# A change to a kernel

A Trainium2 kernel in raw Bass. Each change is traced through the code before it is run; then its result is given, and at the end why.

## The inputs

From the reference program:

~~~python
D_MODEL = 1024
BATCH = 1
SEQ = 256
DEPTH = 1
DEC_BATCH = 8
DEC_SEQ = 1
PAST_LEN = 1024
PAGE_SIZE = 128
POOL_WINDOWS = (2, 4, 8, 16)
N_POOL_GROUPS = len(POOL_WINDOWS)
POOL_GROUP_DIM = D_MODEL // 8
D_POOL = N_POOL_GROUPS * POOL_GROUP_DIM
POOL_STATE_LEN = max(POOL_WINDOWS) - 1
HEAD_DIM = 64
N_HEADS = D_MODEL // 128
D_ATT = N_HEADS * HEAD_DIM
Q_BLOCK = 128
FORGET_BIAS_INIT = 3.0
N_BRANCHES = 2
D_IN = D_POOL + 3 * D_ATT + N_HEADS + N_BRANCHES * D_MODEL
N_EXPERT_GROUPS = 4
EXPERTS_PER_GROUP = 8
N_EXPERTS = N_EXPERT_GROUPS * EXPERTS_PER_GROUP
TOP_K_IN_GROUP = 2
D_EXPERT = D_MODEL // 2
RMS_EPS = 1e-6
kernel_name = 'hybrid_pool_fox_hmoe_step'
~~~

The reference program's inputs, by name, type and shape:

~~~text
x_prompt: float32 [1, 256, 1024]
x_sample: float32 [8, 1, 1024]
cache_k: float32 [1, 80, 128, 8, 64]
cache_v: float32 [1, 80, 128, 8, 64]
cache_logf: float32 [1, 80, 128, 8]
state_pool: float32 [1, 8, 15, 512]
page_table: int32 [8, 8]
norm_mix: float32 [1, 1024]
w_in: float32 [1, 1024, 4104]
b_forget: float32 [1, 8]
w_pool: float32 [1, 4, 128, 128]
pool_scale: float32 [1, 512]
w_up_pool: float32 [1, 512, 1024]
w_up_att: float32 [1, 512, 1024]
w_out: float32 [1, 1024, 1024]
norm_ffn: float32 [1, 1024]
w_router_group: float32 [1, 1024, 4]
b_router_group: float32 [1, 4]
w_router_expert: float32 [1, 4, 1024, 8]
b_router_expert: float32 [1, 4, 8]
w_gate: float32 [1, 32, 1024, 512]
w_up: float32 [1, 32, 1024, 512]
w_down: float32 [1, 32, 512, 1024]
norm_final: float32 [1024]
~~~

## The kernel

This version passes the check below. Parts that the changes do not touch are left out, as marked.

~~~python
import numpy as np
import concourse.bass as bass
from concourse import mybir
from contextlib import ExitStack
F32 = mybir.dt.float32
I32 = mybir.dt.int32
ALU = mybir.AluOpType
ACT = mybir.ActivationFunctionType
AX = mybir.AxisListType
P = 128
D = 1024
DK = D // P
SEQ = 256
PB = SEQ // P
NS = 8
TOK = SEQ + NS
TPAD = SEQ + 32
HEADS, HD = 8, 64
DC = HEADS * HD
CC = DC // P
PAGES, ROWS = 8, 128
NPHYS = 80
WINDOWS = (2, 4, 8, 16)
PLEN = 15
GROUPS, PER_GROUP = 4, 8
EXPERTS = GROUPS * PER_GROUP
FE = 512
FC = FE // P
EPS = 1e-6
QSCALE = HD ** -0.5
BIG = 1e30
C_U, C_Q, C_K, C_V = 0, 1, 2, 3
W_FORGET = 4 * DC
W_GATE = W_FORGET + HEADS
NT = 2 * DK
GPS = DC // P
CAP = 32
RANKS = 288
MAXOVER = 2 * TOK // CAP
NONE = 65536
SLOT = 4096
NSLOT = 9
FRONT = 6
# ... lines 44 to 49 left out
    before = ((t + P - s) < w)[:, :PLEN] / w
# ... lines 51 to 57 left out
def constants():
# ... lines 59 to 74 left out
    late = {
        "later": (s > t),
        "earlier": (s < t),
        "ones": np.ones((P, P)),
        "mask": mask,
        "other": other,
        "valid": valid,
        "first": np.tile(np.arange(EXPERTS, 0, -1.0), (P, 1)),
        "expert": np.tile(np.arange(EXPERTS) * 1.0, (P, 1)),
        "block": np.tile(np.arange(1, 9) * float(CAP), (P, 1)),
        "group": (p // 32)[:, None] * 1.0,
        "part": p[:, None] * 1.0,
    }
    bands = [band(w) for w in WINDOWS]
    pool = {name: np.concatenate([b[i] for b in bands], 1)
            for i, name in enumerate(("first", "full", "before", "state", "mine"))}
    token = (np.arange(3)[None, :, None] * P + p[:, None, None]) + np.zeros((1, 1, 2))
    pay = np.stack([token, 2 * token + np.arange(2)[None, None, :]], -1)
    return early, late, pool, pay.reshape(P, 12).astype(np.int32)
def columns(parts):
    at, out = 0, {}
    for name, a in parts.items():
        out[name] = (at, at + a.shape[1])
        at += a.shape[1]
    return out, at
def build(nc, t):
    early, late, poolc, _ = constants()
    (ce, ne), (cl, nl), (cp, np_) = columns(early), columns(late), columns(poolc)
    ctx = ExitStack()
    with ctx:
        def sb(name, shape, dt=F32):
            return ctx.enter_context(nc.sbuf_tensor(name, shape, dt))
        def sem(name):
            return ctx.enter_context(nc.semaphore(name))
        ring = sb("ring", [P, NSLOT * SLOT + P])
        slot = [ring[:, n * SLOT:(n + 1) * SLOT] for n in range(NSLOT)]
        tok = slot[6].rearrange("p (b c n) -> p b c n", b=PB, c=4)
        qT = slot[7][:, 0:1024].rearrange("p (c n) -> p c n", c=CC)
        kT = slot[7][:, 1024:2048].rearrange("p (c n) -> p c n", c=CC)
        attT = slot[7][:, 2048:2048 + CC * TOK].rearrange("p (c n) -> p c n", c=CC)
        end8 = ring[:, 8 * SLOT:]
        h = end8[:, 0:3 * D].rearrange("p (b n) -> p b n", b=3)
        lfp = end8[:, 3 * D:4 * D]
        lfT = end8[:, 3 * D:3 * D + 512]
        lfC = end8[:, 3 * D + 512:4 * D]
        gates = end8[:, 0:NT * TOK].rearrange("p (n t) -> p n t", n=NT)
        yload = ring[:, 6 * SLOT:9 * SLOT].rearrange("p (b c n) -> p b c n", b=6, c=2)[:, 0:3]
        x = sb("x", [P, 3, D])
        hT = sb("hT", [P, DK, TPAD])
        cea = sb("cea", [P, ne])
        cla = sb("cla", [P, nl])
        E = {n: cea[:, a:b] for n, (a, b) in ce.items()}
        L = {n: cla[:, a:b] for n, (a, b) in cl.items()}
        ident = E["ident"]
        nmix = sb("nmix", [P, DK])
        nffn = sb("nffn", [P, DK])
        pay = sb("pay", [P, 12], I32)
        wf = sb("wf", [P, DK, HEADS])
        wre = sb("wre", [P, GROUPS, DK * PER_GROUP])
        wrg = sb("wrg", [P, DK * GROUPS])
        wr = sb("wr", [P, DK, EXPERTS + GROUPS])
        br = sb("br", [EXPERTS + GROUPS, 1])
        bf = sb("bf", [HEADS, 1])
        pscale = sb("pscale", [P, CC])
        ptab = sb("ptab", [1, NS * PAGES], I32)
        pidx = sb("pidx", [NS * PAGES, 1], I32)
        part = sb("part", [P, DC])
        stat = sb("stat", [P, 32])
        hmax, hsum, hinv = stat[:, 0:2], stat[:, 2:4], stat[:, 4:6]
        nmax, rden, dsc = stat[0:NS, 6:7], stat[0:NS, 7:8], stat[:, 8:16]
        rowsq = sb("rowsq", [P, 3, 1])
        root = sb("root", [P, 3, 1])
        rowt = sb("rowt", [P, 3, 1])
        NFRONT = 7850
        front = sb("front", [P, NFRONT])
        at = [0]
        def carve(n, base=None):
            if base is not None:
                at[0] = base
            at[0] += n
            assert at[0] <= NFRONT, at[0]
            return front[:, at[0] - n:at[0]]
        samp = carve(4 * DC, 0).rearrange("p (c n) -> p c n", c=4)
        qb = carve(DC)
        biasd = carve(DC)
        pooledT = carve(2 * TOK).rearrange("p (i n) -> p i n", i=2)
        mixedT = carve(CC * TOK).rearrange("p (c n) -> p c n", c=CC)
        probs_all = carve(9 * P)
        probs = probs_all[:, 0:6 * P].rearrange("p (i n) -> p i n", i=2)
        probsT = probs_all[:, 6 * P:]
        cpa = end8[:, 0:np_]
        state = end8[:, np_:np_ + DC]
        wpool = end8[:, np_ + DC:np_ + DC + CC * P].rearrange("p (g n) -> p g n", g=CC)
        C = {n: cpa[:, a:b].rearrange("p (g n) -> p g n", g=CC) for n, (a, b) in cp.items()}
        lfd = carve(DC)
        f_ln = lfd[0:HEADS, 0:TOK]
        lf8 = carve(TOK)[0:HEADS]
        cneg = carve(SEQ)[0:HEADS]
        f_z, f_e, f_w, f_min = (probs_all[0:HEADS, i * TOK:(i + 1) * TOK] for i in range(4))
        cq = carve(PB * HEADS).rearrange("p (b n) -> p b n", b=PB)
        lft = carve(3 * HEADS).rearrange("p (b n) -> p b n", b=3)
        snew = carve(NS * HEADS).rearrange("p (b n) -> p b n", b=NS)
        sc = carve(9 * HEADS).rearrange("p (j n) -> p j n", j=9)
        pex = carve(9 * 32).rearrange("p (j n) -> p j n", j=9)
        m1 = carve(HEADS)
        psm = carve(HEADS)
        dg = carve(HEADS)[0:HEADS]
        mk = carve(DC)
        sqout = mixedT.rearrange("p c n -> p (c n)")[:, 0:D]
        xg = carve(256, 0)
        xgT = carve(256).rearrange("p (c g s) -> p c g s", c=2, g=4)
        gu = carve(256)
        sg = carve(P).rearrange("p (c g s) -> p c g s", c=2, g=2)
        hE = carve(P).rearrange("p (c g s) -> p c g s", c=2, g=2)
        ysb = carve(256)
        normf = carve(D)
        lgT = carve(3 * P)
        lg = carve(3 * 36).rearrange("p (b n) -> p b n", b=3)
        ra = carve(3 * 32).rearrange("p (b n) -> p b n", b=3)
        rb = carve(3 * 32).rearrange("p (b n) -> p b n", b=3)
        em = carve(3 * 32).rearrange("p (b n) -> p b n", b=3)
        e1 = carve(3 * 32).rearrange("p (b n) -> p b n", b=3)
        e2 = carve(3 * 32).rearrange("p (b n) -> p b n", b=3)
        rr = carve(3 * 32).rearrange("p (b n) -> p b n", b=3)
        cs = carve(256)
        over = carve(256)
        ones8 = carve(256)
        sqend = carve(D)
        r_gm, r_m1, r_m2, r_top, r_gs, r_ts, tex = (carve(3).unsqueeze(2) for _ in range(7))
        r_oh, r_t4, gex = (carve(3 * GROUPS).rearrange("p (b n) -> p b n", b=3) for _ in range(3))
        slotpos = carve(6).rearrange("p (b c) -> p b c", b=3)
        lst = carve(1)
        wts = sb("wts", [P, 2, 3])
        posI = sb("posI", [P, 3, 2], I32)
        tabI = sb("tabI", [P, EXPERTS, 2], I32)
        gidx = sb("gidx", [P, 2, EXPERTS], I32)
        otab = sb("otab", [P, 2], I32)
        oidx = sb("oidx", [P, 2], I32)
        icolg = sb("icolg", [P, 1], I32)
        icoly = sb("icoly", [P, 1], I32)
        blkI = sb("blkI", [1, 1 + 2 * MAXOVER], I32)
        none = sb("none", [P, RANKS * EXPERTS * 2 // P], I32)
        bank = [ctx.enter_context(nc.psum_tensor(f"bank{i}", [P, 512], F32)) for i in range(8)]
        BIG0, BIG1, PART, SUM, QB, CHAIN, SCORES, TR = range(8)
        filled = [sem(f"bank{i}_filled") for i in range(8)]
        taken = [sem(f"bank{i}_taken") for i in range(8)]
        hs = nc.dram_tensor("h_scratch", [TOK * 4, 256], F32).ap()
        ys = nc.dram_tensor("y_scratch", [TOK * 2 * 4, 256], F32).ap()
        table = nc.dram_tensor("slot_table", [RANKS * EXPERTS, 2], I32).ap()
        STREAM = [("w", C_Q), ("w", C_K), ("w", C_V), ("K", 0), ("V", 0), ("w", C_U), ("K", 1), ("V", 1), ("g", 0),
                  ("K", 2), ("V", 2), ("g", 1), ("K", 3), ("V", 3), ("g", 2), ("K", 4), ("V", 4), ("g", 3),
                  ("K", 5), ("V", 5), ("K", 6), ("V", 6), ("up", 0), ("K", 7), ("V", 7), ("up", 1), ("out", 0), ("out", 1)]
        where = {item: n % FRONT for n, item in enumerate(STREAM)}
        loaded, slot_count = {}, [0] * NSLOT
        for item in STREAM:
            slot_count[where[item]] += 16 * (PAGES if item[0] in "KV" else 1)
            loaded[item] = slot_count[where[item]]
        SLOT_BASE = list(slot_count)
        PLAN = [("proj", C_Q), ("proj", C_K), ("forget", 0), ("proj", C_V), ("pages", 0)] + [("qk", i) for i in range(4)]
        fill = ([("proj", C_U)] + [("pool", g) for g in range(CC + 1)] + [("gate", n) for n in range(NT)]
                + [("head", n) for n in range(HEADS + 1)] + [("up", n) for n in range(DK)])
        length = {"proj": 16, "pool": 1.5, "gate": 3.7, "head": 3, "up": 2}
        pieces = sorted((2 + 13 * b + d, b, name) for b in range(NS) for name, d in
                        (("dq", 0), ("dmax", 9), ("dshift", 11), ("dpv", 14), ("dsum", 18), ("datt", 20)))
        now = 0
        for step in fill:
            while pieces and pieces[0][0] <= now:
                PLAN.append((pieces[0][2], pieces.pop(0)[1]))
            PLAN.append(step)
            now += length[step[0]]
        PLAN += [(name, b) for _, b, name in pieces]
        PLAN += [("merge", n) for n in range(DK)] + [("out", 0), ("norm", 0), ("route", 0)]
        turn, fills, big = {}, [0] * 8, [0]
        def assign(b, *label):
            if b is None:
                b = (BIG0, BIG1)[big[0] % 2]
                big[0] += 1
            turn[label] = (b, fills[b])
            fills[b] += 1
        TPOSE = [(QB, 2, 0), (BIG0, 0, 0), (BIG1, 0, 1), (SCORES, 1, 0), (TR, 1, 1)]
        for i, (b, _, _) in enumerate(TPOSE):
            assign(b, "hT", 0, i)
        for step, a in PLAN:
            if step == "proj":
                assign(PART, "part", a), assign(SUM, "sum", a), assign(None, "proj", a, 0), assign(None, "proj", a, 1)
            elif step == "forget":
                assign(CHAIN, "forget"), assign(CHAIN, "forgetT")
            elif step == "pages":
                assign(SCORES, "pagesT"), assign(SCORES, "bias")
            elif step == "qk":
                assign(TR, "qk", a)
            elif step == "dq":
                assign(QB, "dq", a)
            elif step in ("dmax", "dshift", "datt"):
                assign(CHAIN, step, a)
            elif step == "dpv":
                assign(PART, "dpv", a), assign(CHAIN, "den", a)
            elif step == "dsum":
                assign(SUM, "dsum", a)
            elif step == "pool":
                if a < CC:
                    assign(None, "pool", a)
                if a:
                    assign(None, "mix", a - 1)
            elif step in ("gate", "up", "merge"):
                assign(None, step, a)
            elif step == "head":
                if a < HEADS:
                    assign(SCORES, "scores", a)
                if a:
                    assign(TR, "pT", a - 1), assign(TR, "pv", a - 1)
            elif step == "out":
                for half in range(2):
                    assign((PART, QB)[half], "opart", half), assign(SUM, "osum", half)
                for i in range(4):
                    assign((BIG0, BIG1, SCORES, TR)[i], "out", i)
            elif step == "norm":
                for i, (b, _, _) in enumerate(TPOSE):
                    assign(b, "hT", 1, i)
            elif step == "route":
                assign(PART, "logits"), assign(SUM, "logitsT"), assign(BIG0, "ranks"), assign(CHAIN, "blocks")
        s_slot = [sem(f"slot{i}_loaded") for i in range(NSLOT)]
        in_xs, in_xp, in_ce, in_cl, in_nm, in_wf, in_ptab, in_pidx, in_pool, in_route, in_nf, in_lfp = (
            sem(n) for n in ("x_sample_in", "x_prompt_in", "early_consts_in", "late_consts_in", "norm_mix_in", "forget_weights_in",
                             "page_table_in", "page_index_in", "pool_weights_in", "router_in", "norm_final_in", "page_forgets_in"))
        out_tok, out_pool, out_y = sem("prompt_rows_written"), sem("outputs_written_by_pool"), sem("y_written")
        l_dve = sem("dve_link")
        s_sq, l_act, s_h, s_pad = sem("rough_roots_ready"), sem("act_link"), sem("rows_normalised"), sem("pads_set")
        s_fz, s_fexp, s_fw, s_fln, s_lf, s_lfd = (sem(n) for n in (
            "forget_logits_ready", "forget_exp", "forget_exp_plus_one", "forget_ln", "log_forget_ready", "page_forgets_summed"))
        s_kused, s_m1, s_dg, s_pex, s_psm, s_rden = (sem(n) for n in (
            "K_slots_used", "page_max_ready", "max_diagonal_ready", "decode_probs_ready", "prob_sums_ready", "inverse_sums_ready"))
        s_kprod = sem("key_products_ready")
        s_rmax, s_exp, s_probs, s_merge = sem("row_max_ready"), sem("prompt_exp_ready"), sem("probs_ready"), sem("branches_merged")
        s_hs, s_gsh, s_gex, s_tsh, s_tex = (sem(n) for n in (
            "h2_written", "group_logits_shifted", "group_exp_ready", "top_logits_shifted", "top_exp_ready"))
        s_rr, s_pos, s_scat, s_tab, s_idx, s_none, s_clear = (sem(n) for n in (
            "routed_ready", "positions_ready", "table_written", "table_read", "indices_ready", "sentinel_made", "table_cleared"))
        s_wr = sem("router_ready")
        s_otab, s_oidx = sem("later_table_read"), sem("later_indices_ready")
        s_lst, s_icg, s_icy = sem("blocks_listed"), sem("gather_index_ready"), sem("scatter_index_ready")
        s_xg, s_xt, s_xgT, s_gu, s_gusb, s_guT, s_sg, s_hE, s_dn, s_ysb, s_yst = (sem(n) for n in (
            "tokens_gathered", "tokens_transposed", "tokensT_ready", "gate_up_in_psum", "gate_up_copied", "gate_up_transposed",
            "silu_ready", "hidden_ready", "down_in_psum", "expert_rows_ready", "expert_rows_scattered"))
        s_yl = [sem(f"expert_rows_loaded{i}") for i in range(3)]
        s_zero, s_x3, s_fin = sem("gather_buffer_zeroed"), sem("residual_added"), sem("final_rows_ready")
        w_in = t["w_in"][0]
        cache = {"K": t["cache_k"][0].rearrange("g r h d -> g r (h d)"), "V": t["cache_v"][0].rearrange("g r h d -> g r (h d)")}
        y_rows = ys.rearrange("(t c q) n -> t c (q n)", c=2, q=4)
        h_rows = hs.rearrange("(t q) n -> t (q n)", q=4)
        ident8 = ident[0:NS, 0:NS]
        ones = L["ones"]
        BLOCKS = ((2, NS), (0, P), (1, P))
        def count_full(*label):
            b, n = turn[label]
            return filled[b], n + 1
        def count_taken(*label):
            b, n = turn[label]
            return taken[b], n + 1
        last_use = {("w", c): ("proj", c, 1) for c in range(4)}
        last_use.update({("g", n): ("gate", GPS * n + GPS - 1) for n in range(4)})
        last_use.update({("V", b): ("dpv", b) for b in range(NS)})
        last_use.update({("up", 0): ("up", DK - 1), ("up", 1): ("merge", DK - 1), ("out", 0): ("out", 2 * PB - 1), ("out", 1): ("out", 2 * PB - 1)})
        def count_used(item):
            return (s_kused, item[1] + 1) if item[0] == "K" else count_full(*last_use[item])
        def wait_loaded(eng, *item):
            eng.wait_ge(s_slot[where[item]], loaded[item])
            return slot[where[item]]
        def load_matrix(eng, e, m, q):
            src = t[("w_gate", "w_up", "w_down")[m]][0, bass.ds(e, 1)]
            if m < 2:
                eng.dma_start(slot[q], src.rearrange("e (p k) f -> p (e k f)", p=P)).then_inc(s_slot[q], 16)
            else:
                eng.dma_start(slot[q].rearrange("p (j n) -> p j n", j=FC), src.rearrange("e (j p) n -> p (e j) n", p=P)).then_inc(s_slot[q], 16)
        AFTER = [SLOT_BASE[m] + 16 * len(range(0, EXPERTS, 3)) for m in range(3)]
        by_block = table.rearrange("(j s e) c -> j s e c", s=CAP, e=EXPERTS)
        def later_blocks(eng, step):
            eng.wait_ge(*count_taken("blocks"))
            count = eng.value_load(blkI[0:1, 0:1], min_val=0, max_val=MAXOVER)
            with eng.If(count > 0):
                with eng.Fori(0, count) as r:
                    step(r)
            return count
        block = ctx.enter_context(nc.Block())
        @block.sync
        def _(sp):
            sp.dma_start(x[0:NS, 2, :], t["x_sample"].rearrange("b s d -> (b s) d")).then_inc(in_xs, 16)
            sp.dma_start(cea[:], t["c_early"]).then_inc(in_ce, 16)
            sp.dma_start(x[:, 0:PB, :], t["x_prompt"][0].rearrange("(b p) d -> p b d", p=P)).then_inc(in_xp, 16)
            for n, item in enumerate(STREAM):
                if n >= FRONT:
                    sp.wait_ge(*count_used(STREAM[n - FRONT]))
                kind, a = item
                dst, done = slot[where[item]], s_slot[where[item]]
                if kind in "wg":
                    first = a * DC if kind == "w" else W_GATE + a * DC
                    sp.dma_start(dst.rearrange("p (k n) -> p k n", k=DK),
                                 w_in[:, first:first + DC].rearrange("(p k) n -> p k n", p=P)).then_inc(done, 16)
                elif kind in "KV":
                    if item == ("K", 0):
                        sp.wait_ge(in_ptab, 16)
                    for j in range(PAGES):
                        page = sp.value_load(ptab[0:1, a * PAGES + j:a * PAGES + j + 1], min_val=0, max_val=NPHYS - 1)
                        sp.dma_start(dst[:, j * DC:(j + 1) * DC],
                                     cache[kind][bass.ds(page, 1)].rearrange("g r n -> (g r) n")).then_inc(done, 16)
                else:
                    src = (t["w_up_pool"][0] if a == 0 else t["w_up_att"][0]) if kind == "up" else t["w_out"][0, a * DC:(a + 1) * DC]
                    sp.dma_start(dst.rearrange("p (k n) -> p k n", k=CC), src.rearrange("(k p) n -> p k n", p=P)).then_inc(done, 16)
            for q in range(NSLOT):
                if q < FRONT:
                    sp.wait_ge(*count_used([i for i in STREAM if where[i] == q][-1]))
                elif q == 6:
                    sp.wait_ge(*count_full("pv", HEADS - 1))
                    sp.wait_ge(*count_full("pool", CC - 1))
                    sp.wait_ge(out_tok, 16 * 3)
                elif q == 7:
                    sp.wait_ge(*count_full("merge", DK - 1))
                else:
                    sp.wait_ge(s_hs, 16 * 2)
                    for i in range(len(TPOSE)):
                        sp.wait_ge(*count_full("hT", 1, i))
                load_matrix(sp, q // 3, q % 3, q)
            with sp.Fori(0, (EXPERTS - 5) // 3) as i:
                for r in range(3):
                    sp.wait_ge(s_gu, 3 * i + r + 1)
                    load_matrix(sp, 3 * i + (3 + r), 0, 3 * r)
                    load_matrix(sp, 3 * i + (3 + r), 1, 3 * r + 1)
                    sp.wait_ge(s_dn, 3 * i + r + 1)
                    load_matrix(sp, 3 * i + (3 + r), 2, 3 * r + 2)
            for e in range(EXPERTS - 2, EXPERTS):
                sp.wait_ge(s_gu, e - 2)
                load_matrix(sp, e, 0, 3 * (e % 3))
                load_matrix(sp, e, 1, 3 * (e % 3) + 1)
                sp.wait_ge(s_dn, e - 2)
                load_matrix(sp, e, 2, 3 * (e % 3) + 2)
            def later_block(r):
                sp.wait_ge(s_dn, r + EXPERTS)
                e = sp.value_load(blkI[0:1, bass.ds(r + 1, 1)], min_val=0, max_val=EXPERTS - 1)
                for mat in range(3):
                    load_matrix(sp, e, mat, mat)
                j = sp.value_load(blkI[0:1, bass.ds(r + (1 + MAXOVER), 1)], min_val=0, max_val=7)
                sp.wait_ge(s_oidx, r)
                for q in range(4):
                    sp.dma_start(otab[CAP * q:CAP * (q + 1)], by_block[bass.ds(j + 1, 1), :, bass.ds(e, 1)].rearrange("j s e c -> (j s) (e c)")).then_inc(s_otab, 16)
            n_later = later_blocks(sp, later_block)
            sp.wait_ge(s_yst, 16 * n_later + 16 * EXPERTS)
            sp.dma_start(yload[0:NS, 2], y_rows[SEQ:TOK]).then_inc(s_yl[0], 16)
            sp.dma_start(yload[:, 0], y_rows[0:P]).then_inc(s_yl[1], 16)
            sp.dma_start(yload[:, 1], y_rows[P:2 * P]).then_inc(s_yl[2], 16)
            y_out = t["y_prompt"][0].rearrange("(b p) d -> p b d", p=P)
            sp.wait_ge(s_fin, 1)
            sp.dma_start(t["y_sample"].rearrange("b s d -> (b s) d"), x[0:NS, 2, :]).then_inc(out_y, 16)
            for b in range(PB):
                sp.wait_ge(s_fin, b + 2)
                sp.dma_start(y_out[:, b], x[:, b, :]).then_inc(out_y, 16)
            sp.wait_ge(out_y, 16 * 3)
            sp.wait_ge(out_tok, 16 * 3)
            sp.wait_ge(out_pool, 16 * 6)
        @block.gpsimd
        def _(pool):
            g = nc.gpsimd
            g.memset(none[:], NONE).then_inc(s_none, 1)
            pool.wait_ge(s_none, 1)
            g.dma_start(table.rearrange("(p n) c -> p (n c)", p=P), none[:]).then_inc(s_clear, 16)
            g.dma_start(t["new_pool_sample"][0, :, 0:PLEN - 1, :], t["state_pool"][0, :, 1:PLEN, :]).then_inc(out_pool, 16)
            pool.wait_ge(in_pidx, 16)
            g.indirect_dma_start(lfp[0:NS * PAGES, :], None, t["cache_logf"][0].rearrange("g r h -> g (r h)"),
                                 bass.IndirectOffsetOnAxis(pidx[:, 0:1], 0), bounds_check=NPHYS - 1).then_inc(in_lfp, 16)
            pool.wait_ge(in_route, 16 * 6)
            g.tensor_copy(wr[:, :, 0:EXPERTS].rearrange("p k (g e) -> p k g e", g=GROUPS), wre[:].rearrange("p g (k e) -> p k g e", k=DK)).then_inc(s_wr, 1)
            g.tensor_copy(wr[:, :, EXPERTS:], wrg[:].rearrange("p (k g) -> p k g", k=DK)).then_inc(s_wr, 1)
            for step, a in PLAN:
                if step == "forget":
                    pool.wait_ge(*count_taken("forgetT"))
                    g.dma_start(t["new_logf_prompt"][0, 0].rearrange("(b p) n -> p b n", p=P), lft[:, 0:2]).then_inc(out_pool, 16)
                    g.dma_start(t["new_logf_sample"][0, :, 0], lft[0:NS, 2]).then_inc(out_pool, 16)
                elif step == "proj" and a != C_Q:
                    for b in range(PB):
                        pool.wait_ge(*count_taken("proj", a, b))
                    pool.wait_ge(*count_taken("sum", a))
                    if a == C_U:
                        g.dma_start(t["new_pool_prompt"][0, 0], tok[P - PLEN:P, 1, C_U, :]).then_inc(out_tok, 16)
                        g.dma_start(t["new_pool_sample"][0, :, PLEN - 1, :], samp[0:NS, C_U, :]).then_inc(out_pool, 16)
                    else:
                        k = "k" if a == C_K else "v"
                        g.dma_start(t[f"new_{k}_prompt"][0, 0].rearrange("(b p) h d -> p b (h d)", p=P), tok[:, :, a, :]).then_inc(out_tok, 16)
                        g.dma_start(t[f"new_{k}_sample"][0, :, 0].rearrange("b h d -> b (h d)"), samp[0:NS, a, :]).then_inc(out_pool, 16)
            pool.wait_ge(s_clear, 16)
            pool.wait_ge(s_pos, 1)
            for b in (2, 0, 1):
                n = NS if b == 2 else P
                for c in range(2):
                    g.indirect_dma_start(table, bass.IndirectOffsetOnAxis(posI[0:n, b, c:c + 1], 0),
                                         pay[0:n, 4 * b + 2 * c:4 * b + 2 * c + 2], None, bounds_check=RANKS * EXPERTS - 1).then_inc(s_scat, 16)
            pool.wait_ge(s_zero, 1)
            pool.wait_ge(s_hs, 16 * 2)
            pool.wait_ge(s_idx, 1)
            nought = pool.alloc_register("nought")
            pool.reg_mov(nought, 0)
            h_last, y_last = pool.alloc_register("last_h_row"), pool.alloc_register("last_y_row")
            def gather(n, rows):
                pool.reg_add(h_last, nought, TOK * 4 - 1)
                g.tensor_copy(icolg[:], rows).then_inc(s_icg, 1)
                pool.wait_ge(s_icg, n + 1)
                pool.reg_add(h_last, nought, TOK * 4 - 1)
                g.indirect_dma_start(xg[:], None, hs, bass.IndirectOffsetOnAxis(icolg[:, 0:1], 0),
                                     bounds_check=h_last, oob_is_err=False).then_inc(s_xg, 16)
            def scatter(n, rows):
                pool.wait_ge(s_ysb, n + 1)
                pool.reg_add(y_last, nought, TOK * 8 - 1)
                g.tensor_copy(icoly[:], rows).then_inc(s_icy, 1)
                pool.wait_ge(s_icy, n + 1)
                pool.reg_add(y_last, nought, TOK * 8 - 1)
                g.indirect_dma_start(ys, bass.IndirectOffsetOnAxis(icoly[:, 0:1], 0), ysb[:], None,
                                     bounds_check=y_last, oob_is_err=False).then_inc(s_yst, 16)
            gather(0, gidx[:, 0, 0:1])
            with pool.Fori(0, EXPERTS - 1) as e:
                pool.wait_ge(s_xt, e + 1)
                gather(e + 1, gidx[:, 0, bass.ds(e + 1, 1)])
                scatter(e, gidx[:, 1, bass.ds(e, 1)])
            scatter(EXPERTS - 1, gidx[:, 1, EXPERTS - 1:EXPERTS])
            def later_block(r):
                pool.wait_ge(s_oidx, r + 1)
                gather(r + EXPERTS, oidx[:, 0:1])
                scatter(r + EXPERTS, oidx[:, 1:2])
            later_blocks(pool, later_block)
        @block.scalar
        def _(act):
            s = nc.scalar
            act.dma_start(nmix[:], t["norm_mix"][0].rearrange("(p k) -> p k", p=P)).then_inc(in_nm, 16)
            act.dma_start(pidx[:], t["page_table"].rearrange("b (j o) -> (b j) o", o=1)).then_inc(in_pidx, 16)
            act.dma_start(ptab[:], t["page_table"].rearrange("(o b) j -> o (b j)", o=1)).then_inc(in_ptab, 16)
            act.dma_start(wf[:], w_in[:, W_FORGET:W_FORGET + HEADS].rearrange("(p k) n -> p k n", p=P)).then_inc(in_wf, 16)
            act.dma_start(bf[:], t["b_forget"].rearrange("o n -> n o")).then_inc(in_wf, 16)
            act.dma_start(cla[:], t["c_late"]).then_inc(in_cl, 16)
            act.dma_start(nffn[:], t["norm_ffn"][0].rearrange("(p k) -> p k", p=P)).then_inc(in_route, 16)
            act.dma_start(wre[:], t["w_router_expert"][0].rearrange("g (p k) e -> p g (k e)", p=P)).then_inc(in_route, 16)
            act.dma_start(wrg[:], t["w_router_group"][0].rearrange("(p k) g -> p (k g)", p=P)).then_inc(in_route, 16)
            act.dma_start(br[0:EXPERTS], t["b_router_expert"][0].rearrange("g (e o) -> (g e) o", o=1)).then_inc(in_route, 16)
            act.dma_start(br[EXPERTS:EXPERTS + GROUPS], t["b_router_group"].rearrange("o n -> n o")).then_inc(in_route, 16)
            act.dma_start(pay[:], t["c_pay"]).then_inc(in_route, 16)
            def full(*label):
                act.wait_ge(*count_full(*label))
                return bank[turn[label][0]]
            links = [0]
            def link(ins):
                links[0] += 1
                ins.then_inc(l_act, 1)
                act.wait_ge(l_act, links[0])
            def mean_square(b, n, out):
                link(s.activation(out[0:n, :], x[0:n, b, :], ACT.Square, scale=D ** -0.5, accum_out=rowsq[0:n, b]))
                link(s.activation(root[0:n, b], rowsq[0:n, b], ACT.Ln, bias=cea[0:n, ne - 1:ne]))
                s.activation(root[0:n, b], root[0:n, b], ACT.Exp, scale=-0.5).then_inc(s_sq, 1)
            act.wait_ge(in_ce, 16)
            for b, n in BLOCKS:
                act.wait_ge(*((in_xs, 16) if b == 2 else (in_xp, 16)))
                mean_square(b, n, sqout)
            for i in range(len(TPOSE)):
                act.wait_ge(*count_full("hT", 0, i))
            act.dma_start(cpa[:], t["c_pool"]).then_inc(in_pool, 16)
            act.dma_start(state[0:NS * PLEN, :], t["state_pool"][0].rearrange("b j n -> (b j) n")).then_inc(in_pool, 16)
            act.dma_start(wpool[:], t["w_pool"][0].rearrange("g p n -> p g n")).then_inc(in_pool, 16)
            act.dma_start(pscale[:], t["pool_scale"][0].rearrange("(g p) -> p g", p=P), allow_slow_non_contiguous=True).then_inc(in_pool, 16)
            for step, a in PLAN:
                if step == "proj":
                    src = full("part", a)
                    if turn["sum", a][1]:
                        act.wait_ge(filled[SUM], turn["sum", a][1])
                    s.copy(part[:], src[:]).then_inc(taken[PART], 1)
                    for b in range(PB):
                        src = full("proj", a, b)
                        s.copy(tok[:, b, a, :], src[:]).then_inc(taken[turn["proj", a, b][0]], 1)
                elif step == "forget":
                    act.wait_ge(s_fz, 1)
                    link(s.activation(f_e, f_z, ACT.Abs))
                    s.activation(f_e, f_e, ACT.Exp, scale=-1.0).then_inc(s_fexp, 1)
                    act.wait_ge(s_fw, 1)
                    s.activation(f_ln, f_w, ACT.Ln).then_inc(s_fln, 1)
                elif step == "pages":
                    s.copy(lfT, full("pagesT")[:]).then_inc(taken[SCORES], 1)
                    s.copy(biasd, full("bias")[:]).then_inc(taken[SCORES], 1)
                elif step == "qk":
                    out = (qT, kT)[a // 2][:, :, (a % 2) * P:(a % 2 + 1) * P]
                    src = full("qk", a)[:].rearrange("p (c n) -> p c n", c=CC)
                    s.activation(out, src, ACT.Copy, scale=QSCALE if a < 2 else 1.0).then_inc(taken[TR], 1)
                elif step == "dq":
                    src = full("dq", a)
                    if a:
                        act.wait_ge(s_kprod, a)
                    s.activation(qb, src[:], ACT.Copy, scale=QSCALE).then_inc(taken[QB], 1)
                elif step == "dshift":
                    act.wait_ge(*count_taken("dshift", a))
                    if a:
                        act.wait_ge(*count_full("den", a - 1))
                    else:
                        act.wait_ge(s_pad, 3)
                    s.activation(pex[:, :, 0:HEADS], sc, ACT.Exp).then_inc(s_pex, 1)
                elif step == "dpv":
                    src = full("dpv", a)
                    act.wait_ge(filled[SUM], turn["dsum", a][1])
                    s.copy(part[:], src[:]).then_inc(taken[PART], 1)
                elif step == "pool":
                    if a < CC:
                        src = full("pool", a)
                        if a >= 2:
                            act.wait_ge(*count_full("mix", a - 2))
                        s.copy(pooledT[:, a % 2], src[:, 0:TOK]).then_inc(taken[turn["pool", a][0]], 1)
                    if a:
                        src = full("mix", a - 1)
                        if a == 1:
                            act.wait_ge(in_pool, 16 * 4)
                        s.activation(mixedT[:, a - 1], src[:, 0:TOK], ACT.Copy, scale=pscale[:, a - 1:a]).then_inc(taken[turn["mix", a - 1][0]], 1)
                elif step == "gate":
                    src = full("gate", a)
                    s.activation(gates[:, a], src[:, 0:TOK], ACT.Tanh, scale=0.5).then_inc(taken[turn["gate", a][0]], 1)
                elif step == "head":
                    if a < HEADS:
                        act.wait_ge(s_rmax, a + 1)
                        pr = probs[:, a % 2]
                        s.activation(pr[:, 0:P], pr[:, 0:P], ACT.Exp, bias=hmax[:, 0:1], accum_out=hsum[:, 0:1]).then_inc(s_exp, 1)
                        s.activation(pr[:, P:3 * P], pr[:, P:3 * P], ACT.Exp, bias=hmax[:, 1:2], accum_out=hsum[:, 1:2]).then_inc(s_exp, 1)
                    if a:
                        src = full("pT", a - 1)
                        if a >= 2:
                            act.wait_ge(*count_full("pv", a - 2))
                        s.copy(probsT, src[:, 0:3 * P]).then_inc(taken[TR], 1)
                elif step == "out":
                    for half in range(2):
                        src = full("opart", half)
                        act.wait_ge(filled[SUM], turn["osum", half][1])
                        s.copy(part[:], src[:]).then_inc(taken[turn["opart", half][0]], 1)
                elif step == "norm":
                    for i, (b, n) in enumerate(BLOCKS):
                        if b == 2:
                            act.wait_ge(*count_taken("osum", 1))
                            act.wait_ge(*count_full("up", DK - 1))
                        else:
                            act.wait_ge(*count_taken("out", 2 * b))
                            act.wait_ge(*count_taken("out", 2 * b + 1))
                        mean_square(b, n, sqout)
                    act.wait_ge(s_h, 4)
                    act.dma_start(h_rows[SEQ:TOK], h[0:NS, 2]).then_inc(s_hs, 16)
                    act.wait_ge(s_h, 6)
                    act.dma_start(h_rows[0:SEQ].rearrange("(b p) n -> p b n", p=P), h[:, 0:PB]).then_inc(s_hs, 16)
                elif step == "route":
                    act.wait_ge(out_pool, 16 * 6)
# ... lines 621 to 628 left out
            def hidden(n):
                act.wait_ge(s_gu, n + 1)
                s.copy(gu, bank[SUM][:, 0:256]).then_inc(s_gusb, 1)
                act.wait_ge(s_guT, n + 1)
                s.activation(sg, bank[QB][:, 0:256].rearrange("p (c g s) -> p c g s", c=2, g=4)[:, :, 0:2], ACT.Silu).then_inc(s_sg, 1)
# ... lines 634 to 640 left out
        def _(dve):
            v = nc.vector
            links = [0]
            def link(ins):
                links[0] += 1
                ins.then_inc(l_dve, 1)
                dve.wait_ge(l_dve, links[0])
            def full(*label):
                dve.wait_ge(*count_full(*label))
                return bank[turn[label][0]]
# ... lines 651 to 653 left out
            def refine_root(b, n):
                r, a, t2 = root[0:n, b], rowsq[0:n, b], rowt[0:n, b]
                link(v.tensor_scalar(a, a, EPS, None, ALU.add))
                link(v.tensor_tensor(t2, r, r, ALU.mult))
                link(v.tensor_tensor(t2, t2, a, ALU.mult))
                link(v.tensor_scalar(t2, t2, -0.5, 1.5, ALU.mult, ALU.add))
                link(v.tensor_tensor(r, r, t2, ALU.mult))
            def normalise(b, n):
                refine_root(b, n)
                v.tensor_scalar(h[0:n, b].rearrange("t (k p) -> t p k", k=DK), x[0:n, b].rearrange("t (p k) -> t p k", k=DK), root[0:n, b], None,
                                ALU.mult).then_inc(s_h, 1)
            def transposed(which, norm):
                for i, (k, b, half) in enumerate(TPOSE):
                    src = full("hT", which, i)
                    if b == 2:
                        v.tensor_tensor(hT[:, :, SEQ:TOK], src[:, 0:DK * NS].rearrange("p (k t) -> p k t", k=DK),
                                        norm[:].unsqueeze(2).to_broadcast([P, DK, NS]), ALU.mult).then_inc(taken[k], 1)
                    else:
                        ks = slice(4 * half, 4 * half + 4)
                        v.tensor_tensor(hT[:, ks, b * P:(b + 1) * P], src[:].rearrange("p (k t) -> p k t", k=4),
                                        norm[:, ks].unsqueeze(2).to_broadcast([P, 4, P]), ALU.mult).then_inc(taken[k], 1)
# ... lines 675 to 679 left out
            def run_plan():
                for step, a in PLAN:
                    if step == "proj":
                        v.tensor_copy(samp[0:NS, a, :], full("sum", a)[0:NS, :]).then_inc(taken[SUM], 1)
                    elif step == "forget":
# ... lines 685 to 693 left out
                        link(v.tensor_tensor(f_ln, f_ln, f_e, ALU.mult))
                        link(v.tensor_scalar(f_w, f_z, 1e-30, None, ALU.max))
                        link(v.reciprocal(f_w, f_w))
                        link(v.tensor_tensor(f_ln, f_ln, f_w, ALU.mult))
# ... lines 698 to 727 left out
                    elif step == "dq":
# ... lines 729 to 740 left out
                        link(v.tensor_copy(sc[:, PAGES], snew[:, a]))
                        v.tensor_reduce(m1, sc.rearrange("p j h -> p h j"), AX.X, ALU.max).then_inc(s_m1, 1)
                    elif step == "dmax":
                        link(v.tensor_reduce(nmax, full("dmax", a)[0:HEADS, 0:P], AX.X, ALU.max, negate=True))
                        v.tensor_scalar(dg, ident8, nmax, None, ALU.mult).then_inc(taken[CHAIN], 1)
                    elif step == "dshift":
# ... lines 747 to 760 left out
                    elif step == "head":
                        if a < HEADS:
# ... lines 763 to 769 left out
                            dve.wait_ge(*count_taken("scores", a))
                            v.tensor_reduce(hmax[:, 0:1], pr[:, 0:P], AX.X, ALU.max, negate=True)
                            v.tensor_reduce(hmax[:, 1:2], pr[:, P:3 * P], AX.X, ALU.max, negate=True).then_inc(s_rmax, 1)
                            dve.wait_ge(s_exp, 2 * a + 2)
                            link(v.reciprocal(hinv, hsum))
# ... lines 775 to 809 left out
            def first_of_equals(out, values, top, n, scratch):
                link(v.tensor_reduce(top, values, AX.X, ALU.max))
                link(v.tensor_tensor(scratch, values, top.to_broadcast([P, 3, n]), ALU.is_equal))
                link(v.tensor_tensor(scratch, scratch, L["first"][:, EXPERTS - n:].unsqueeze(1).to_broadcast([P, 3, n]), ALU.mult))
                link(v.tensor_reduce(r_top, scratch, AX.X, ALU.max))
                link(v.tensor_tensor(out, scratch, r_top.to_broadcast([P, 3, n]), ALU.is_equal))
            def route():
# ... lines 817 to 876 left out
            def later_block(r):
                dve.wait_ge(s_otab, 64 * (r + 1))
                dve.wait_ge(s_icy, r + EXPERTS)
                v.tensor_scalar(oidx[:], otab[:], 4.0, L["group"], ALU.mult, ALU.add).then_inc(s_oidx, 1)
                block_rows(r + EXPERTS)
# ... lines 882 to 894 left out
        def _(pe):
            m = nc.tensor
            def free(*label):
                b, n = turn[label]
                if n:
                    pe.wait_ge(taken[b], n)
                return bank[b]
            def transposes(which):
                for i, (k, b, half) in enumerate(TPOSE):
                    out = free("hT", which, i)
                    pe.wait_ge(s_h, 3 * which + (1, 2, 3)[(2, 0, 1).index(b)])
                    if b == 2:
                        for c in range(DK):
                            last = m.transpose(out[:, c * NS:(c + 1) * NS], h[0:NS, 2, c * P:(c + 1) * P], ident8)
                    else:
                        for c in range(4):
                            last = m.transpose(out[:, c * P:(c + 1) * P], h[:, b, (4 * half + c) * P:(4 * half + c + 1) * P], ident)
                    last.then_inc(filled[k], 1)
# ... lines 913 to 917 left out
            for step, a in PLAN:
# ... lines 919 to 946 left out
                elif step == "pages":
                    out = free("pagesT")
                    pe.wait_ge(in_lfp, 16)
                    rows = lfp[0:NS * PAGES].rearrange("p (r h) -> p h r", h=HEADS)
                    for hh in range(HEADS):
                        last = m.transpose(out[:, 64 * hh:64 * hh + 64], rows[:, hh], ident[0:64, 0:64])
                    last.then_inc(filled[SCORES], 1)
                    out = free("bias")
# ... lines 955 to 1142 left out
_INS = ["x_prompt", "x_sample", "cache_k", "cache_v", "cache_logf", "state_pool", "page_table", "norm_mix", "w_in", "b_forget",
        "w_pool", "pool_scale", "w_up_pool", "w_up_att", "w_out", "norm_ffn", "w_router_group", "b_router_group",
        "w_router_expert", "b_router_expert", "w_gate", "w_up", "w_down", "norm_final"]
_OUTS = [("y_prompt", (1, SEQ, D)), ("y_sample", (NS, 1, D)), ("new_k_prompt", (1, 1, SEQ, HEADS, HD)), ("new_v_prompt", (1, 1, SEQ, HEADS, HD)),
         ("new_logf_prompt", (1, 1, SEQ, HEADS)), ("new_pool_prompt", (1, 1, PLEN, DC)), ("new_k_sample", (1, NS, 1, HEADS, HD)),
         ("new_v_sample", (1, NS, 1, HEADS, HD)), ("new_logf_sample", (1, NS, 1, HEADS)), ("new_pool_sample", (1, NS, PLEN, DC))]
def kernel(**inputs):
# ... lines 1150 to 1157 left out
    t = {name: nc.dram_tensor(name, a.shape, mybir.dt.from_np(a.dtype), kind="ExternalInput").ap() for name, a in arrays.items()}
    for name, shape in _OUTS:
        t[name] = nc.dram_tensor(name, shape, F32, kind="ExternalOutput").ap()
# ... lines 1161 to 1164 left out
~~~

## The check

Each version is built for the chip and then run in the instruction-level simulator with its race detector on. The run must end, and the outputs must be finite and agree with the reference within bounds. A version can fail by a data race, a semaphore race, a deadlock, NaN or inf, wrong values, a read of memory that it has not written, or a refusal by the build. The simulator fills memory that was never written with NaN and refuses most reads of bytes that still belong to an earlier tile. The race detector takes semaphore waits and drains, with what follows from them, as order. Queue order serves between TensorE's matmuls and transposes, except in the row-tile case below; on another engine it does not order a compute instruction's write after an earlier compute instruction's read, whatever the distance. It also counts as data races, when nothing orders them, two engines on one PSUM bank and 32-partition quadrant, reads included; two matmuls from different row tiles of one tiling mode into one bank and quadrant; and two Pool instructions in which different Q7 cores both read or both write the same 16 partitions, the cores being counted from each operand's start partition. A wait on an engine's compute instruction covers its earlier compute instructions. Most reads of SBUF or PSUM bytes last written under another tensor's name are refused, padding included.

## Change 1, to the kernel above

~~~diff
--- before.py
+++ after.py
@@ -473,16 +473,14 @@
             pool.reg_mov(nought, 0)
             h_last, y_last = pool.alloc_register("last_h_row"), pool.alloc_register("last_y_row")
             def gather(n, rows):
-                pool.reg_add(h_last, nought, TOK * 4 - 1)
-                g.tensor_copy(icolg[:], rows).then_inc(s_icg, 1)
+                g.tensor_tensor(icolg[:], rows, rows, ALU.max).then_inc(s_icg, 1)
                 pool.wait_ge(s_icg, n + 1)
                 pool.reg_add(h_last, nought, TOK * 4 - 1)
                 g.indirect_dma_start(xg[:], None, hs, bass.IndirectOffsetOnAxis(icolg[:, 0:1], 0),
                                      bounds_check=h_last, oob_is_err=False).then_inc(s_xg, 16)
             def scatter(n, rows):
                 pool.wait_ge(s_ysb, n + 1)
-                pool.reg_add(y_last, nought, TOK * 8 - 1)
-                g.tensor_copy(icoly[:], rows).then_inc(s_icy, 1)
+                g.tensor_tensor(icoly[:], rows, rows, ALU.max).then_inc(s_icy, 1)
                 pool.wait_ge(s_icy, n + 1)
                 pool.reg_add(y_last, nought, TOK * 8 - 1)
                 g.indirect_dma_start(ys, bass.IndirectOffsetOnAxis(icoly[:, 0:1], 0), ysb[:], None,
~~~

### Trace

1. Hunks, in order.
   - `gather`: the first `pool.reg_add(h_last, nought, TOK * 4 - 1)` goes. The `icolg` write changes from `g.tensor_copy(icolg[:], rows)` to `g.tensor_tensor(icolg[:], rows, rows, ALU.max)`, with the same `then_inc(s_icg, 1)`.
   - `scatter`: the same two edits, on `y_last`, `icoly` and `s_icy`.
   - No buffer, PSUM bank, shape or semaphore count is added.

2. Register, gather: does any read of `h_last` come before a write? Its only reader is `bounds_check=h_last`. In each call the surviving `pool.reg_add(h_last, nought, TOK * 4 - 1)` stands after `pool.wait_ge(s_icg, n + 1)` and before the indirect DMA. `nought` is set by `reg_mov(nought, 0)` before the first call. The value is 0 + 264*4 - 1 = 1055, on call 0, inside the Fori, and in the later blocks alike. The removed line wrote the same 1055, and nothing between the two reads it.

3. Register, scatter: `y_last` = 264*8 - 1 = 2111, set after `pool.wait_ge(s_icy, n + 1)` and before the DMA. The removed write had no reader either. No wait or increment hung on either removed line.

4. Operand legality. `icolg` and `icoly` are [P, 1] I32 in SBUF. `rows` is a [P, 1] slice of `gidx` (I32, [P, 2, 32]) or of `oidx` (I32, [P, 2]), also SBUF. There is no PSUM operand, so the GpSimd ban does not apply. All operands start at partition 0 with 128 partitions. The GPSIMD page of the Trainium skill describes two-input elementwise work on that engine, with the two reads time-multiplexed over one port, so naming the same bytes twice costs time only. Inside the loop both inputs carry `bass.ds(e + 1, 1)` or `bass.ds(e, 1)`, and the passing copy already took that dynamic slice once. The Trainium skill does not say how many dynamic operands one instruction may hold.

5. Is the integer value kept? The same page says a 32-bit integer add is natively exact, and the ordinary elementwise path computes in fp32. Real rows are at most 1055 for gather and 2111 for scatter. The sentinel is `NONE = 65536`. The visible `oidx` formula is 4*value + group, giving 262144 + 3 = 262147. All are far below 2^24, so fp32 holds them exactly and max(v, v) = v. The code that builds `gidx` is in the omitted part of `route`. It is unchanged, and the same kind of table feeds it. Indices past 1055 or 2111 stay out of range under `oob_is_err=False`.

6. Are the inputs ready? `pool.wait_ge(s_idx, 1)` precedes `gather(0, ...)`, and `pool.wait_ge(s_oidx, r + 1)` precedes each later gather. Both inputs name the bytes the copy read, so no new bytes are read.

7. Loop by hand.
   - Call 0: `s_icg` goes to 1, wait >= 1, DMA to `xg`.
   - Trip e=0: wait `s_xt` >= 1, gather(1) takes `s_icg` to 2. Then scatter(0) waits `s_ysb` >= 1, and `s_icy` goes to 1.
   - Trip e=15: gather(16) reaches 17, scatter(15) reaches 16.
   - Last trip e=30: gather(31) reaches 32, scatter(30) reaches 31. Then scatter(31) reaches 32.
   - Each instruction still gives exactly one increment, so the counts agree.

8. Could the write of `icolg` pass the earlier DMA's read of it? Gather(e+1) starts after `s_xt` >= e + 1, tokens transposed. That event depends on the previous gather having landed, through PE lines left out but not touched. The `icoly` write stands behind `s_ysb` >= n + 1, whose DVE side is in omitted `block_rows`, also untouched. The new op writes the same bytes at the same position in both orders, and a sequencer register op supplied no ordering of memory.

9. Does the second read widen a hazard with DVE? `later_block` on DVE rewrites `oidx` after `dve.wait_ge(s_icy, r + EXPERTS)`. For r=1 that is 33, reached by scatter(32), whose `tensor_tensor` reads `oidx[:, 1:2]`. Gather(32)'s read of `oidx[:, 0:1]` is an earlier Pool instruction, covered by that wait and by the `s_icg` wait as well. Both inputs finish before the increment. For r=0 the threshold is 32, from scatter(31), with no earlier `oidx` reader.

10. Q7 cores: each core reads and writes its own 16 partitions for all operands, so no two cores meet on a partition. The index DMA comes after the completion wait. The port lock shared with VectorE can delay an instruction but cannot cycle, since neither holds it across a semaphore wait.

11. Weighing. The riskiest access is the doubled dynamic read of `gidx` in an integer max. Its value is closed by 262147 < 2^24, its order by `pool.wait_ge(s_idx, 1)`, and the register by the surviving `reg_add`. A refusal of integer max on this engine is the small remaining doubt. The forecast is that the version passes.

Verdict before the run: it passes the check (chance of passing: 88 in 100).

### Result

The version was refused by the build.

~~~text
AssertionError: tensor_tensor on nc.gpsimd: max on dt.int32 tiles is rejected by neuron-cc (NCC_EBIR039 "Integer operation max with dtype int32 not supported on Pool engine"): the neuron-cc build used here keeps 32-bit integer compares, max and min on the Vector engine by policy (the compiler back end's canOpExecuteOnPool), not for want of a Pool datapath; use nc.vector.tensor_tensor, and revisit this check if neuron-cc changes that policy
  line 1159, in kernel: build(nc, t)
  line 433, in build: @block.gpsimd
  line 488, in _: gather(0, gidx[:, 0, 0:1])
  line 476, in gather: g.tensor_tensor(icolg[:], rows, rows, ALU.max).then_inc(s_icg, 1)
~~~

## Trying a fix

The build refuses `max` on `dt.int32` tiles in `tensor_tensor` on `nc.gpsimd`. The change brought this in: `gather(0, gidx[:, 0, 0:1])`, reported as line 488, reaches the `icolg` write, reported as line 476, with I32 operands throughout. Step 11 held this only as a remaining doubt. The build stops at the first case; the `icoly` write in `scatter` has the same slip. A repair needs a two-input Pool operation that returns `rows` and is admitted for I32. The Trainium skill's GPSIMD Engine Reference gives a 32-bit integer add as native and exact there, so the second input must be an I32 zero column. `none` can supply it: its one printed reader, the clearing DMA, has landed after `pool.wait_ge(s_clear, 16)`. Moving the max to Vector would need new cross-engine waits.

~~~diff
--- before.py
+++ after.py
@@ -461,4 +461,6 @@
                         g.dma_start(t[f"new_{k}_sample"][0, :, 0].rearrange("b h d -> b (h d)"), samp[0:NS, a, :]).then_inc(out_pool, 16)
             pool.wait_ge(s_clear, 16)
+            g.memset(none[:, 0:1], 0).then_inc(s_none, 1)
+            pool.wait_ge(s_none, 2)
             pool.wait_ge(s_pos, 1)
             for b in (2, 0, 1):
@@ -474,5 +476,5 @@
             h_last, y_last = pool.alloc_register("last_h_row"), pool.alloc_register("last_y_row")
             def gather(n, rows):
-                g.tensor_tensor(icolg[:], rows, rows, ALU.max).then_inc(s_icg, 1)
+                g.tensor_tensor(icolg[:], rows, none[:, 0:1], ALU.add).then_inc(s_icg, 1)
                 pool.wait_ge(s_icg, n + 1)
                 pool.reg_add(h_last, nought, TOK * 4 - 1)
@@ -481,5 +483,5 @@
             def scatter(n, rows):
                 pool.wait_ge(s_ysb, n + 1)
-                g.tensor_tensor(icoly[:], rows, rows, ALU.max).then_inc(s_icy, 1)
+                g.tensor_tensor(icoly[:], rows, none[:, 0:1], ALU.add).then_inc(s_icy, 1)
                 pool.wait_ge(s_icy, n + 1)
                 pool.reg_add(y_last, nought, TOK * 8 - 1)
~~~

Both index writes become I32 adds of zero, so the refused operation is gone and the rows keep their values. The new memset follows the completed clear, and `s_none` reaches 2 before any add reads the column. No SBUF is added, and `s_icg` and `s_icy` keep their counts. The remaining risks are an unprinted use of `none` or `s_none` and a build rule on the add's dynamic operand; both look small. Chance of passing: 91 in 100.

The patched version passed the check.

The run confirms that an all-I32 `ALU.add` is accepted at both writes, with one dynamic operand, and that the zeroed column of `none` is ordered; it was not run on a chip. The patch cures the fault for the check. It gives up the max and the doubled read of `rows`, but keeps the two-input form and the removal of both `reg_add` lines. The try says that a repair needs a two-input operation; that holds only if this form is kept, since putting `g.tensor_copy` back at both writes would also remove the refused operation. Neither write was tested alone.

## Why change 1 failed

The deciding rule comes from the build's own message: in `tensor_tensor`, the compiler keeps 32-bit integer compares, max and min on the Vector engine by policy, not for want of a Pool datapath. Before the change, `g.tensor_copy` wrote the indices with no ALU operation, so the rule did not apply to these lines.

On a chip. The build refuses this version, so no program exists and nothing reaches a chip.

The trace in hindsight. Step 4 went wrong. It is headed "Operand legality" and checks dtype, memory, start partition and the dynamic slice, but not whether the pair `ALU.max` with I32 is allowed on GpSimd. It took a general account of two-input elementwise work as permission for this operation.

Step 5 singled out the 32-bit integer add as natively exact, then used this for precision alone. Beside `ALU.max` on I32 tiles, that narrow statement marked the operation as one needing its own check, and it also pointed to the operation that the patched version uses.

Step 11 did name "A refusal of integer max on this engine" but called it a "small remaining doubt", with nothing to support "small". The printed lines `g = nc.gpsimd`, the I32 declarations and `ALU.max` supply the engine, dtype and operation that the rule compares.

Steps 2 and 3 on the registers, the semaphore counts of step 7 and the values of step 5 hold, but they could not decide a build refusal.

To carry over. When a change replaces a copy on GpSimd with an arithmetic instruction, check the triple of engine, ALU operation and dtype, not only the operands. Here, in `tensor_tensor`, the build keeps 32-bit integer compares, `max` and `min` off that engine, while an all-int32 `add` is accepted and exact.
